# A change to a kernel

A Trainium2 kernel in Tile. Each change is traced through the code before it is run; then its result is given, and at the end why.

## The inputs

From the reference program:

~~~python
D_MODEL = 1024
BATCH = 1
SEQ = 512
DEPTH = 1
HEAD_DIM = 64
H_NSA = 4
H_DIL = 6
H_SB = 6
DIL_PAIRS = ((128, 1), (512, 4), (2048, 16))
N_DIL_GROUPS = len(DIL_PAIRS)
H_PER_DIL = H_DIL // N_DIL_GROUPS
CMP_LEN = 32
CMP_STRIDE = 16
CMP_HIDDEN = 128
SEL_BLOCK = 64
SEL_TOPK = 16
WIN_NSA = 512
Q_BLOCK = 128
D_FF = 4 * D_MODEL
N_SOFTMAX_HEADS = H_NSA + H_DIL
RMS_EPS = 1e-6
NEG_INF = -1e30
FORCE_BONUS = 1e4
NSA_Q_W = H_NSA * HEAD_DIM
NSA_KV_W = 6 * HEAD_DIM
NSA_GATE_W = 3 * H_NSA
DIL_W = 3 * H_DIL * HEAD_DIM
SB_W = 3 * H_SB * HEAD_DIM
D_PROJ = NSA_Q_W + NSA_KV_W + NSA_GATE_W + DIL_W + SB_W
PROJ_SPLITS = (NSA_Q_W, NSA_Q_W + NSA_KV_W, NSA_Q_W + NSA_KV_W + NSA_GATE_W,
               NSA_Q_W + NSA_KV_W + NSA_GATE_W + DIL_W)
D_CAT = (H_NSA + H_PER_DIL + H_SB) * HEAD_DIM
DEPTH_2 = 2
CHUNK = 64
N_MIXERS = 2
RWKV_HEAD = 64
RWKV_HEADS = D_MODEL // RWKV_HEAD
DECAY_LORA = 64
AAA_LORA = 64
MV_LORA = 32
GATE_LORA = 160
GN_EPS = 64e-5
CONV_WIDTH = 31
def setup_inputs(seed=0):
    out = dict(first_inputs(seed))
    for name, value in second_inputs(seed + 1).items():
        if name != "x":
            out[name + "_2"] = value
    return out
def setup_inputs(seed=0):
    import zlib
    import numpy as np
    out = dict(_drawn_inputs(seed))
    spreads = {}
    factors = {'norm_mix': 3.493,
     'qk_gain_nsa': 8.0,
     'qk_gain_dil': 8.0,
     'cmp_pe': 2.995,
     'mem_norm_g_2': 8.0,
     'norm_xattn_g_2': 8.0,
     'rwkv_w1_2': 3.434,
     'rwkv_w2_2': 3.43,
     'rwkv_ln_g_2': 3.316,
     'rwkv_ln_b_2': 8.0,
     'conv_b_in_2': 7.59,
     'conv_dw_b_2': 4.285,
     'conv_ln_g_2': 2.875,
     'conv_ln_b_2': 8.0,
     'conv_b_out_2': 5.16}
    for name, (base, spread) in spreads.items():
        noise = np.random.default_rng([zlib.crc32(name.encode()), seed]).standard_normal(out[name].shape)
        drawn = base * np.exp(spread * noise) if base else spread * noise
        out[name] = jnp.asarray(drawn.astype(out[name].dtype))
    for name, factor in factors.items():
        out[name] = (out[name] * factor).astype(out[name].dtype)
    return out
~~~

## The kernel

This version passes the check below. Parts that the changes do not touch are left out, as marked.

~~~python
import numpy as np
from contextlib import ExitStack
import concourse.bacc as bacc
import concourse.bass as bass
import concourse.tile as tile
from concourse import mybir
from concourse.bass_utils import run_bass_kernel_spmd
F32 = mybir.dt.float32
F32R = mybir.dt.float32r
BF = mybir.dt.bfloat16
AF = mybir.ActivationFunctionType
ALU = mybir.AluOpType
AX = mybir.AxisListType
PSUM = bass.MemoryType.PSUM
P = 128
S = 512
D = 1024
KT = 8
NEG = -1e30
def fm(v):
    return np.asarray(v).reshape(-1, P).T
def pack(w, nb, kb=8):
    K, N = w.shape
    return w.reshape(K // (P * kb), kb, P, N // nb, nb).transpose(0, 3, 2, 1, 4).reshape(
        K // (P * kb), N // nb, P, kb * nb)
def consts():
# ... lines 27 to 46 left out
    out["has_cmp"] = (t[:, :, 0] >= 31) * 1.0
    pp, cc = p % 64, c % 64
    for i in range(6):
        m = 1 << i
        out[f"lv{i}"] = ((p // 64 == c // 64) & (pp // (2 * m) == cc // (2 * m)) & (pp // m % 2 == 1)
                         & (cc // m % 2 == 0)) * 1.0
    out["ones64"] = ((p // 64) == (c // 64)) * 1.0
    out["m_rw"] = np.where(c < 64, cc > pp, cc >= pp) * 1.0
    out["two_i"] = 2.0 * (p == c)
    out["ctr64"] = 1.0 * (p == c) - out["blk64"]
    return {k: np.ascontiguousarray(v, dtype=np.float32) for k, v in out.items()}
BF_CONSTS = ("m_causal", "m_strict", "m_band", "m4", "m4c", "m16", "m16c") + tuple(f"lv{i}" for i in range(6))
def slopes():
    i = np.arange(1, 11, dtype=np.float32)
    return np.exp2(-8.0 * i / 10).astype(np.float32)
def host(inp):
# ... lines 63 to 66 left out
    cols, at = [], {}
    def vec(name, m):
        m = np.asarray(m, np.float32)
        at[name] = (sum(q.shape[1] for q in cols), m.shape[1])
        cols.append(m)
    vec("norm_mix", fm(inp["norm_mix"][0]))
    vec("norm_mlp", fm(inp["norm_mlp"][0]))
# ... lines 74 to 121 left out
    a["conv_out"] = pack(b["conv_w_out"][0], 256)[0]
    r = {k[5:]: v[0] for k, v in b.items() if k.startswith("rwkv_") and v.shape[0]}
    for i in range(6):
        vec(f"mu{i}", fm(r["mu"][i]))
# ... lines 126 to 145 left out
class K:
    def __init__(self, ctx, tc, I, at):
        self.tc, self.nc, self.I, self.at = tc, tc.nc, I, at
        nc = self.nc
        e = lambda **k: ctx.enter_context(tc.tile_pool(**k))
        self.pool = lambda s, **k: s.enter_context(tc.tile_pool(reuse_waits="tile", **k))
# ... lines 152 to 154 left out
        self.vecs = self.cp.tile([P, I["vecs"].shape[1]], F32, name="vecs")
# ... lines 156 to 161 left out
        call = self.cp.tile([P, nf], F32, name="call")
        nc.sync.dma_start(call, I["c_f32"][:, nbf:])
        ball = self.cp.tile([P, nbf], BF, name="ball")
        with tc.tile_pool(name="ctmp", bufs=1, reuse_waits="tile") as tp:
            raw = tp.tile([P, nbf], F32, name="craw")
# ... lines 167 to 174 left out
        for k in ("ident", ):
            b = self.cp.tile([P, P], BF, name="b_" + k)
            nc.vector.tensor_copy(b, self.c[k])
            self.c["b_" + k] = b
        for k in ("negtri", "negone"):
            b = self.cp.tile([P, P], F32R, name="r_" + k)
# ... lines 181 to 183 left out
        for i, (key, v) in enumerate(((1e-6, 1e-6), (64e-5, 64e-5), (1e-5, 1e-5), ("lnh", -np.log(2.0)),
                                      ("lnk", 14 * np.log(2.0)))):
            t = self.cp.tile([P, 1], F32, name=f"eps{i}")
# ... lines 187 to 189 left out
    def tables(self, after):
        with self.tc.issue_after(after.ins):
            self.nc.scalar.preload_act_table_set("natural_log_exp_and_others")
    def v(self, name, i=0, rows=slice(0, P)):
        o, n = self.at[name]
        return self.vecs[rows, o + i:o + i + 1]
    def load_x(self, src):
        self.xs_ = ExitStack()
        xp = self.pool(self.xs_, name="x", bufs=1, side="right")
        self.x = []
        for k in range(KT):
            x = xp.tile([P, S], F32, name=f"x{k}")
            self.nc.sync.dma_start(x, src[k])
            self.x.append(x)
    def spill_x(self):
        d = self.tc.dram_tile([KT, P, S], F32, name="x_spill")
        for k in range(KT):
            self.nc.sync.dma_start(d[k], self.x[k])
        self.xs_.close()
        return d
    def psum(self, s, n, name="mm"):
        self.mm = self.pool(s, name=name, bufs=n, space=PSUM)
    def wpool(self, s):
        self.wr = self.pool(s, name="wr", bufs=2)
        self.wh = self.pool(s, name="wh", bufs=2)
    def weights(self, src, n):
        nc = self.nc
        w = src.shape[-1]
        raw = self.wr.tile([P, w], F32, name="raw")
        nc.sync.dma_start(raw, src)
        hi = self.wh.tile([P, w], F32R, name="whi")
        lo = self.wh.tile([P, w], F32R, name="wlo")
        nc.scalar.copy(hi, raw)
        nc.vector.tensor_tensor(lo, raw, hi.bitcast(F32), op=ALU.subtract)
        return hi.rearrange("p (k n) -> p k n", n=n), lo.rearrange("p (k n) -> p k n", n=n)
    def split(self, pool, src, tag, gain=None, shape=None, bufs=None):
        nc = self.nc
        hi = pool.tile(shape or [P, S], F32R, name=tag + "h", bufs=bufs)
        lo = pool.tile(shape or [P, S], F32R, name=tag + "l", bufs=bufs)
        if gain is None:
            nc.scalar.copy(hi, src)
            nc.vector.tensor_tensor(lo, src, hi.bitcast(F32), op=ALU.subtract)
        else:
            nc.scalar.activation(hi, src, AF.Copy, scale=gain)
            nc.vector.scalar_tensor_tensor(lo, src, gain, hi.bitcast(F32), op0=ALU.mult, op1=ALU.subtract)
        return hi, lo
    def mm3(self, ps, wh, wl, xh, xl, start, stop):
        nc = self.nc
        nc.tensor.matmul(ps, wl, xh, start=start, stop=False)
        nc.tensor.matmul(ps, wh, xl, start=False, stop=False)
        nc.tensor.matmul(ps, wh, xh, start=False, stop=stop)
    def lin_fm(self, w, xs, m, n=P, order=None, nt=S):
        ps = self.mm.tile([P, S], F32, name="ps")[:, :nt]
        wh, wl = w
        last = len(xs) - 1
        for k, (xh, xl) in enumerate(xs):
            kk = order[k] if order else k
            self.mm3(ps, wh[:, kk, m * P:m * P + n], wl[:, kk, m * P:m * P + n], xh, xl, k == 0, k == last)
        return ps
    def lin_tm(self, w, xs, i, n):
        ps = self.mm.tile([P, S], F32, name="ps")
        wh, wl = w
        last = len(xs) - 1
        s = slice(i * P, i * P + P)
        for k, (xh, xl) in enumerate(xs):
            self.mm3(ps[:, :n], xh[:, s], xl[:, s], wh[:, k, :n], wl[:, k, :n], k == 0, k == last)
        return ps[:, :n]
    def rstd_from(self, pool, ps, tag, n=S, eps=1e-6, out=None, scale=1.0, bias="lnh"):
        nc = self.nc
        t = pool.tile([P, n], F32, name=tag + "_t", bufs=1)
        nc.scalar.activation(t, ps, AF.Ln, scale=scale, bias=self.epsc[eps] if eps else 0.0)
        h = pool.tile([P, n], F32, name=tag + "_h", bufs=1)
        nc.scalar.activation(h, t, AF.Exp, scale=-0.5, bias=self.epsc[bias])
        t = pool.tile([P, n], F32, name=tag + "_t", bufs=1)
# ... lines 264 to 271 left out
    def rms(self, tiles, tag="rms", n=S, pool=None):
        nc = self.nc
        out = (pool or self.st).tile([P, n], F32, name=tag)
        with ExitStack() as s:
            self.rms_(self.pool(s, name=tag + "_p", bufs=1), tiles, tag, n, out)
        return out
    def rms_(self, pool, tiles, tag, n, out):
        nc = self.nc
        acc = None
        for k, x in enumerate(tiles):
            q = pool.tile([P, n], F32, name=tag + ("_q" if k else "_a"), bufs=2 if k else 1)
# ... lines 283 to 287 left out
        ps = self.mm.tile([P, S], F32, name="ps")
        nc.tensor.matmul(ps[:, :n], self.c["ones_d"], acc, start=True, stop=True)
        self.rstd_from(pool, ps[:, :n], tag, n, out=out)
def first_block(ctx, k):
# ... lines 292 to 299 left out
    psc = k.mm.tile([P, S], F32, name="ps")
    for i in range(4):
        nc.tensor.transpose(psc[:, i * P:i * P + P], rstd[:, i * P:i * P + P], c["ident"])
    rcol = keep.tile([P, 4], F32, name="rcol")
    nc.vector.tensor_copy(rcol, psc.rearrange("p (i q) -> p i q", q=P)[:, :, 0])
    qa = keep.tile([66, 10, S], F32, name="qa")
    ka = keep.tile([66, 8, S], F32, name="ka")
    kc = keep.tile([66, 32], F32, name="kc")
# ... lines 308 to 310 left out
    stk = [keep.tile([P, S], F32, name=f"stk{i}") for i in range(2)]
    V = keep.tile([P, 4, 896], F32, name="V")
    gl = keep.tile([P, 4, 12], F32, name="gl")
    sq = [keep.tile([P, S], F32, name=f"sq{i}") for i in range(3)]
    sk = [keep.tile([P, S], F32, name=f"sk{i}") for i in range(3)]
    with ExitStack() as s1:
# ... lines 317 to 320 left out
        def qknorm(ps, gains, outs, scale=1.0):
            raw = tp.tile([P, S], F32, name="raw_qk")
            nc.vector.tensor_tensor(raw, ps, rstd, op=ALU.mult)
            s = tp.tile([P, S], F32, name="sq_qk", bufs=1)
            nc.scalar.activation(s, raw, AF.Square)
            ms = k.mm.tile([P, S], F32, name="ps")
            nc.tensor.matmul(ms, c["blk64"], s, start=True, stop=True)
            y = k.rstd_from(tp, ms, "qkn")
            for h in range(2):
                r = slice(64 * h, 64 * h + 64)
                nc.vector.scalar_tensor_tensor(outs[h], raw[r], gains[h], y[r], op0=ALU.mult, op1=ALU.mult)
        gq = keep.tile([P, 2], F32, name="gq")
# ... lines 333 to 373 left out
    def finish(o, i):
        cat[i] = cp.tile([P, S], F32, name=f"cat{i}")
        nc.scalar.copy(cat[i], o)
    ap = e(s1, name="fb_sb", bufs=1)
    for pr in range(3):
        o = op.tile([P, S], F32, name="o")
        for h in range(2):
# ... lines 381 to 383 left out
            for j in (3, 2, 1, 0):
                n = S - P * j
                z = sp.tile([P, S], F32, name="s")
                nc.tensor.matmul(z[:, :n], sk[pr][r, j * P:j * P + P], sq[pr][r, j * P:], start=True, stop=False)
                nc.tensor.matmul(z[:, :P], c["b_ident"], c["m_strict"], start=False, stop=True)
                t = ap.tile([P, S], F32, name="sb_t")
# ... lines 390 to 392 left out
                g = ap.tile([P, S], F32, name=f"sb_g{j}")
                nc.vector.tensor_tensor(g[:, :n], z[:, :n], t[:, :n], op=ALU.max)
                gh = ap.tile([P, S], F32R, name=f"sb_h{j}", bufs=1)
                gw = ap.tile([P, S], F32R, name=f"sb_l{j}", bufs=1)
                if n > P:
                    nc.scalar.copy(gh[:, :n], g[:, :n])
                    nc.vector.tensor_tensor(gw[:, :n], g[:, :n], gh[:, :n].bitcast(F32), op=ALU.subtract)
                spl.append((j, g, gh, gw))
                for jj, gg, ggh, ggw in spl:
                    m = S - P * jj
# ... lines 403 to 410 left out
                a = ap.tile([P, S], F32, name="sb_a")
# ... lines 412 to 418 left out
    gate = keep.tile([P, 4, 12], F32, name="gate")
    k.tables(nc.scalar.activation(gate, gl, AF.Sigmoid))
    gcv = gate.rearrange("p i (h b) -> p i h b", b=3)
    gcm = keep.tile([P, 4, 4], F32, name="gcm")
    for i in range(4):
        nc.vector.tensor_scalar(gcm[:, i], gcv[:, i, :, 0], c["has_cmp"][:, i:i + 1], None, op0=ALU.mult)
    w2 = ap.tile([P, 2, 64], F32, name="cw2", bufs=1)
    nc.sync.dma_start(w2.rearrange("p a b -> p (a b)"), k.I["cmp_w2"])
    hid = []
    for j in range(2):
        rhs = c1.tile([P, 16, 32], F32, name="c_rhs")
# ... lines 430 to 435 left out
        ps = k.mm.tile([P, S], F32, name="ps")
        for l in range(16):
            if l % 8 == 0:
                w1 = c1.tile([P, 8, P], F32, name="cw1", bufs=2)
                nc.sync.dma_start(w1.rearrange("p b c -> p (b c)"), k.I["cmp_w1"][:, (j * 16 + l) * P:(j * 16 + l + 8) * P])
            nc.tensor.matmul(ps[:, :31], w1[:, l % 8], rhs[:, l, :31], start=(l == 0), stop=(l == 15))
        h = ap.tile([P, 32], F32, name="c_hid")
        act = nc.scalar.activation(h[:, :31], ps[:, :31], AF.Gelu_apprx_tanh)
        if j:
            k.tables(act)
        hid.append(h)
    s1.close()
    ps = k.mm.tile([P, S], F32, name="ps")
    nc.tensor.matmul(ps[:64, :31], w2[:, 0], hid[0][:, :31], start=True, stop=True)
    kraw = ap.tile([64, 32], F32, name="c_kraw", bufs=1)
    nc.scalar.copy(kraw[:, :31], ps[:64, :31])
    ksq = ap.tile([64, 32], F32, name="c_ksq", bufs=1)
    nc.scalar.activation(ksq[:, :31], ps[:64, :31], AF.Square)
    ps = k.mm.tile([P, S], F32, name="ps")
# ... lines 455 to 458 left out
    ps = k.mm.tile([P, S], F32, name="ps")
    nc.tensor.matmul(ps[:31, :64], hid[1][:, :31], w2[:, 1], start=True, stop=True)
    vc = ap.tile([32, 64], F32, name="vc", bufs=1)
    nc.scalar.copy(vc[:31], ps[:31, :64])
    ps = k.mm.tile([P, S], F32, name="ps")
# ... lines 464 to 467 left out
    sc = ap.tile([P, 4, 4, 32], F32, name="c_s", bufs=1)
# ... lines 469 to 471 left out
    cm = ap.tile([P, 16], F32, name="c_m", bufs=1)
# ... lines 473 to 476 left out
    cl = ap.tile([P, 16], F32, name="c_l", bufs=1)
# ... lines 478 to 482 left out
    def softmax_branch(q, kk, masks, nm=None, probs=None):
        pass
    def transpose_pv(probs, o, r, vsl, starts, stop):
        js = sorted({j for _, j in probs}, reverse=True)
        for j in js:
            qs = [i for i in range(4) if (i, j) in probs]
            lo, n = qs[0], len(qs)
            pt = sp.tile([P, S], F32, name="s")
            for i in qs:
                nc.tensor.transpose(pt[:, (i - lo) * P:(i - lo) * P + P], probs[i, j], c["ident"])
            pts = ap.tile([P, S], F32, name="pts", bufs=3)
            eng = nc.scalar.copy if (j % 2 == 0) else nc.vector.tensor_copy
            eng(pts[:, :n * P], pt[:, :n * P])
            nc.tensor.matmul(o[r, lo * P:(lo + n) * P], V[:, j, vsl], pts[:, :n * P],
                             start=starts and j == js[0], stop=stop and j == js[-1], skip_group_check=True)
    for pr in range(2):
        o = op.tile([P, S], F32, name="o")
        for hh in range(2):
            h = 2 * pr + hh
            r = hs[hh]
            pt = sp.tile([P, S], F32, name="s")
            for i in range(4):
                nc.tensor.transpose(pt[:31, i * P:i * P + P], sc[:, h, i, :31], c["ident"])
            pts = ap.tile([P, S], F32, name="pts", bufs=3)
            nc.scalar.copy(pts[:31], pt[:31])
            nc.tensor.matmul(o[r], vc[:31], pts[:31], start=True, stop=True)
            for br in range(2):
                probs = {}
                nm = ap.tile([P, 4], F32, name="nm")
                l = ap.tile([P, 4], F32, name="l")
                p = [ap.tile([P, (i + 1) * P], F32, name=f"p{i}") for i in range(4)]
                for i in range(4):
                    n = (i + 1) * P
                    z = sp.tile([P, S], F32, name="s")
# ... lines 517 to 529 left out
    o = op.tile([P, S], F32, name="o")
    mk = [("m_causal", "m_band"), ("m4c", "m4"), ("m16c", "m16")]
    for hh in range(2):
        r = hs[hh]
        pr_ = [{}, {}, {}]
        for i in range(4):
            zs = []
            nm = ap.tile([P, 4], F32, name="nm3")
            l = ap.tile([P, 4], F32, name="l3")
            for g in range(3):
# ... lines 540 to 542 left out
                z = sp.tile([P, S], F32, name="s")
# ... lines 544 to 548 left out
                nc.vector.tensor_reduce(nm[:, g:g + 1], z[:, :n], axis=AX.X, op=ALU.max)
                zs.append((z, lo, nb))
            nc.vector.tensor_reduce(nm[:, 3:4], nm[:, 0:3], axis=AX.X, op=ALU.max, negate=True)
            ps_ = []
            for g in range(3):
                z, lo, nb = zs[g]
                p = ap.tile([P, nb * P], F32, name=f"d{g}_{i}", bufs=1)
                nc.scalar.activation(p, z[:, :nb * P], AF.Exp, bias=nm[:, 3:4], accum_out=l[:, g:g + 1])
                ps_.append(p)
            nc.vector.tensor_reduce(l[:, 3:4], l[:, 0:3], axis=AX.X, op=ALU.add)
            nc.vector.reciprocal(l[:, 3:4], l[:, 3:4])
# ... lines 560 to 579 left out
def residual(k, blocks, xs, order=None, bias=None):
    nc = k.nc
    for b in range(4):
        w = k.weights(blocks[b], 256)
        for m in range(2):
            ps = k.lin_fm(w, xs, m, order=order)
            i = 2 * b + m
            if bias:
                nc.vector.scalar_tensor_tensor(k.x[i], ps, k.v(bias, i), k.x[i], op0=ALU.add, op1=ALU.add)
            else:
                nc.vector.tensor_tensor(k.x[i], ps, k.x[i], op=ALU.add)
def mlp(k):
    nc, tc = k.nc, k.tc
    with ExitStack() as s1:
# ... lines 594 to 600 left out
        for ch in range(4):
            hid = []
            for b in range(4):
                w = k.weights(k.I["w_up"][ch * 4 + b], 256)
                for m in range(2):
                    ps = k.lin_fm(w, xs, m)
                    t = tp.tile([P, S], F32, name="ht")
                    nc.vector.scalar_tensor_tensor(t, ps, 0.0, rstd, op0=ALU.max, op1=ALU.mult)
                    f = 2 * b + m
                    q = tp.tile([P, S], F32, name="hq")
                    nc.scalar.activation(q, t, AF.Square)
                    hid.append(k.split(hp, q, f"hid{f}"))
            residual(k, k.I["w_down"][ch * 4:ch * 4 + 4], hid)
def mem_kv(k, l, out):
    nc, tc = k.nc, k.tc
    with ExitStack() as s1:
        xp = k.pool(s1, name="mk_x", bufs=1)
        m = []
        for i in range(KT):
            t = xp.tile([P, 256], F32, name=f"mem{i}")
            nc.sync.dma_start(t, k.I["mem"][i])
            m.append(t)
        rstd = k.rms(m, "mrms", 256, xp)
        psc = k.mm.tile([P, S], F32, name="ps")
        for i in range(2):
            nc.tensor.transpose(psc[:, i * P:i * P + P], rstd[:, i * P:i * P + P], k.c["ident"])
        rcol = xp.tile([P, 2], F32, name="mrcol")
# ... lines 628 to 630 left out
        vh = out.tile([P, 2, D], F32R, name="vmh")
        vl = out.tile([P, 2, D], F32R, name="vml")
        tp = k.pool(s1, name="mk_t", bufs=2)
        for b in range(8):
            w = k.weights(k.I[f"xkv{l}"][b], 256)
            for j in range(2):
                t = tp.tile([P, 256], F32, name="kvt")
                if b < 4:
                    ps = k.lin_fm(w, xs, j, nt=256)
                    nc.vector.tensor_tensor(t, ps, rstd, op=ALU.mult)
                    km.append(k.split(out, t, f"km{2 * b + j}", shape=[P, 256]))
                else:
                    ps = k.lin_tm(w, xs, j, 256)
# ... lines 644 to 648 left out
def xattn(k, l):
    nc, tc, c = k.nc, k.tc, k.c
    with ExitStack() as s1:
# ... lines 652 to 658 left out
        with ExitStack() as s2:
# ... lines 660 to 663 left out
            for h in range(4):
                w = k.weights(k.I[f"xq{l}"][h], 256)
                q = []
                for m in range(2):
                    ps = k.lin_fm(w, xs, m)
                    t = qp.tile([P, S], F32, name="qt", bufs=1)
                    nc.vector.scalar_tensor_tensor(t, ps, 0.0625, rstd, op0=ALU.mult, op1=ALU.mult)
                    q.append(k.split(qp, t, f"q{m}"))
                nm = qp.tile([P, 4], F32, name="xnm")
                l_ = qp.tile([P, 4], F32, name="xl")
                pt = [sp.tile([P, S], F32, name="xpt", tag="xpt", bufs=2) for _ in range(2)]
                for i in range(4):
                    z = sp.tile([P, 256], F32, name="xz", tag="xz", bufs=2)
# ... lines 677 to 681 left out
                    p = qp.tile([P, 256], F32, name="xp")
# ... lines 683 to 685 left out
                    for m in range(2):
                        nc.tensor.transpose(pt[m][:, t], p[:, m * P:m * P + P], c["ident"])
                pp = [k.split(qp, pt[m], f"xpp{m}", bufs=1) for m in range(2)]
                for d in range(2):
                    o = sp.tile([P, S], F32, name="xo", tag="xo", bufs=1)
                    cs = slice(h * 256 + d * P, h * 256 + d * P + P)
                    for m in range(2):
                        k.mm3(o, vh[:, m, cs], vl[:, m, cs], pp[m][0], pp[m][1], m == 0, m == 1)
                    os.append(k.split(op, o, f"xo{2 * h + d}"))
        residual(k, k.I[f"xo{l}"], os)
def ffn(k, l):
    nc, tc = k.nc, k.tc
    with ExitStack() as s1:
# ... lines 699 to 705 left out
        us = [[tp.tile([P, S + 2], F32, name=f"u{m}_{i}", bufs=1) for i in range(2)] for m in range(2)]
# ... lines 707 to 710 left out
        for nk in (8, 8, 6):
            hid = []
            for i in range(nk):
                w = k.weights(k.I[f"ffn_in{l}"][f], 256)
                cv = []
                for m in range(2):
# ... lines 717 to 720 left out
                    t = tp.tile([P, S], F32, name=f"cv{m}")
                    nc.scalar.activation(t, u[:, 2:], AF.Copy, scale=d(2))
                    nc.vector.scalar_tensor_tensor(t, u[:, 1:S + 1], d(1), t, op0=ALU.mult, op1=ALU.add)
                    nc.vector.scalar_tensor_tensor(t, u[:, 0:S], d(0), t, op0=ALU.mult, op1=ALU.add)
                    cv.append(t)
                nc.scalar.activation(cv[0], cv[0], AF.Silu)
                nc.vector.tensor_tensor(cv[1], cv[0], cv[1], op=ALU.mult)
                hid.append(k.split(hp, cv[1], f"hid{i}"))
                f += 1
            if nk == 8:
# ... lines 731 to 733 left out
def conformer(k):
    nc, tc, c = k.nc, k.tc, k.c
    W = 31
    with ExitStack() as s1:
# ... lines 738 to 740 left out
        conv = [cp.tile([P, S], F32, name=f"conv{m}") for m in range(KT)]
        with ExitStack() as s2:
# ... lines 743 to 746 left out
            ub = [tp.tile([P, S + W - 1], F32, name=f"ub{i}", bufs=1) for i in range(3)]
            for u in ub:
                nc.vector.memset(u[:, 0:W - 1], 0.0)
            for m in range(KT):
                w = k.weights(k.I["conv_in"][m], 256)
                ps = k.lin_fm(w, xs, 1)
                sg = tp.tile([P, S], F32, name="sg")
# ... lines 754 to 756 left out
                t = tp.tile([P, S], F32, name="t1")
# ... lines 758 to 766 left out
        mean = tp.tile([P, S], F32, name="mean")
        for i in range(2):
            acc = tp.tile([P, S], F32, name="cacc")
            for m in range(KT):
                if i:
                    nc.vector.tensor_tensor(conv[m], conv[m], mean, op=ALU.subtract)
                    q = tp.tile([P, S], F32, name="csq", bufs=2)
# ... lines 774 to 780 left out
            ps = k.mm.tile([P, S], F32, name="ps")
# ... lines 782 to 786 left out
        for m in range(KT):
            t = tp.tile([P, S], F32, name="cy", bufs=2)
            nc.vector.scalar_tensor_tensor(t, conv[m], k.v("conv_ln_g", m), rs, op0=ALU.mult, op1=ALU.mult)
            nc.scalar.activation(t, t, AF.Silu, bias=k.v("conv_ln_b", m))
            ys.append(k.split(tp, t, f"cys{m}"))
        residual(k, k.I["conv_out"], ys, bias="conv_b_out")
def final(k, out):
    nc = k.nc
    with ExitStack() as s1:
        k.psum(s1, 2)
        tp = k.pool(s1, name="fin", bufs=3)
        rstd = k.rms(k.x)
        for i in range(KT):
            t = tp.tile([P, S], F32, name="fo")
            nc.vector.scalar_tensor_tensor(t, k.x[i], k.v("final_norm", i), rstd, op0=ALU.mult, op1=ALU.mult)
            nc.sync.dma_start(out[i], t)
NCH = 8
DEC = float(np.exp(-0.5))
def rwkv(k):
    nc, tc, c = k.nc, k.tc, k.c
    scr = tc.dram_tile([KT, P, 6, S], F32, name="rk_scr")
    with ExitStack() as s1:
        k.psum(s1, 6)
        hp = k.pool(s1, name="rk_h", bufs=1)
        h = [hp.tile([P, S + 1], F32, name=f"h{m}") for m in range(KT)]
        omu = hp.tile([P, 48], F32, name="omu")
        o0, _ = k.at["mu0"]
        nc.vector.tensor_scalar(omu, k.vecs[:, o0:o0 + 48], -1.0, 1.0, op0=ALU.mult, op1=ALU.add)
        scm = hp.tile([P, NCH, 64], F32, name="scm")
# ... lines 816 to 824 left out
        def mix(i):
            out = []
            for m in range(KT):
                t = tp.tile([P, S], F32, name="mx")
                nc.gpsimd.tensor_scalar(t, h[m][:, 0:S], k.v(f"mu{i}", m), None, op0=ALU.mult)
                nc.vector.scalar_tensor_tensor(t, h[m][:, 1:], omu[:, i * 8 + m:i * 8 + m + 1], t, op0=ALU.mult, op1=ALU.add)
                out.append(k.split(mp, t, f"mx{m}"))
            return out
        def put(j, m):
            return tp.tile([P, S], F32, name="ev", bufs=3)
        def stored(j, m, t):
            nc.sync.dma_start(scr[m, :, j], t)
        def big(i, nm, j):
            xs = mix(i)
            for b in range(4):
                w = k.weights(k.I[nm][b], 256)
                for m in range(2):
                    ps = k.lin_fm(w, xs, m)
                    t = put(j, 2 * b + m)
                    (nc.scalar.copy if m else nc.vector.tensor_copy)(t, ps)
                    stored(j, 2 * b + m, t)
        rows = (slice(0, 64), slice(64, P))
        def lora(j):
# ... lines 848 to 852 left out
            la = tp.tile([P, S], F32, name="la", bufs=1)
            lh = tp.tile([P, S], F32R, name="lah", bufs=1)
            ll = tp.tile([P, S], F32R, name="lal", bufs=1)
# ... lines 856 to 858 left out
            for m in range(KT):
                ps = k.mm.tile([P, S], F32, name="ps")
# ... lines 861 to 863 left out
                if j == 0:
                    sg = tp.tile([P, S], F32, name="sg")
# ... lines 866 to 870 left out
        def gates():
# ... lines 872 to 875 left out
            for m in range(2):
                ps = k.lin_fm(w, xs, m)
                t = tp.tile([P, S], F32, name="sg")
                act = nc.scalar.activation(t, ps, AF.Sigmoid)
                gs.append(k.split(tp, t, ("la", "lb")[m], bufs=1))
            k.tables(act)
            for m in range(KT):
# ... lines 883 to 896 left out
    with ExitStack() as s1:
# ... lines 898 to 901 left out
        for m in range(KT):
            z = zp.tile([P, S], F32, name="z", bufs=3)
            nc.sync.dma_start(z, zscr[m])
            zs.append(k.split(zp, z, f"zs{m}"))
        residual(k, k.I["r_w_o"], zs)
def rwkv_core(k, scr, zscr):
# ... lines 908 to 911 left out
    with ExitStack() as s1:
        cp = k.pool(s1, name="rc_c", bufs=1)
        pp = k.pool(s1, name="rc_p", bufs=2)
        hp = k.pool(s1, name="rc_h", bufs=4)
        vp = k.pool(s1, name="rc_v", bufs=2)
# ... lines 917 to 920 left out
        pt = k.pool(s1, name="rc_pt", bufs=4, space=PSUM)
        pc = k.pool(s1, name="rc_pc", bufs=1, space=PSUM)
        py = k.pool(s1, name="rc_py", bufs=2, space=PSUM)
        NZ = 4
        N_ = [cp.tile([P, 4, P], F32, name=f"N{i}") for i in range(NZ)]
        for n in N_:
            for u in range(4):
                nc.vector.tensor_scalar(n[:, u], c["ident"], -1.0, None, op0=ALU.mult)
        Z_ = [[cp.tile([P, 4, P], BF, name=f"Z{l}_{i}") for l in range(5)] for i in range(2)]
        for i in range(2):
            for l in range(5):
                for u in range(4):
                    nc.gpsimd.tensor_copy(Z_[i][l][:, u], c["b_ident"])
        mrw = c["m_rw"]
        bid = c["b_ident"]
        ide = c["ident"]
        two_i = c["two_i"].unsqueeze(1).to_broadcast([P, 4, P])
        one_i = ide.unsqueeze(1).to_broadcast([P, 4, P])
        e1s = [cp.tile([P, NCH, 65], F32, name=f"e1_{i}") for i in range(2)]
        for e in e1s:
            nc.gpsimd.memset(e[:, :, 0:1], 1.0)
        def prep(p, PL):
            pg = pp.tile([P, 4, S], F32, name="pg")
            nc.sync.dma_start(pg, scr[p, :, 0:4])
            vv = pp.tile([P, S], F32, name="vv", bufs=4)
            nc.sync.dma_start(vv, scr[p, :, 4])
            cs, av, kv, rv = [pg[:, j] for j in range(4)]
            e1 = e1s[p % 2]
            nc.scalar.activation(e1[:, :, 1:], v3(cs), AF.Exp, scale=-DEC)
            e3 = cs
            nc.scalar.activation(e3, cs, AF.Exp, scale=DEC)
            AR = pp.tile([P, NCH, 2, 64], F32, name="AR", bufs=2)
            BK = pp.tile([P, NCH, 2, 64], F32, name="BK", bufs=2)
            nc.gpsimd.tensor_tensor(AR[:, :, 1], v3(rv), e1[:, :, 1:], op=ALU.mult)
            kk = ep.tile([P, S], F32, name="kk")
            nc.scalar.activation(kk, kv, AF.Copy, scale=k.v("r_k_k", p))
            sq = ep.tile([P, S], F32, name="q0")
            nc.scalar.activation(sq, kk, AF.Square)
            ps = mm.tile([P, S], F32, name="ps")
            nc.tensor.matmul(ps, c["ones64"], sq, start=True, stop=True)
            n2 = sq
            nc.vector.tensor_scalar(n2, ps, 1e-24, None, op0=ALU.max)
            y = k.rstd_from(ep, n2, "q", eps=0.0, scale=2.0 ** 30, bias="lnk")
            nc.vector.tensor_tensor(kk, kk, y, op=ALU.mult)
            nc.vector.scalar_tensor_tensor(AR[:, :, 0], v3(kk), -1.0, e1[:, :, 0:64], op0=ALU.mult, op1=ALU.mult)
            t = ep.tile([P, S], F32, name="q0")
            nc.gpsimd.tensor_tensor(t, kk, av, op=ALU.mult)
            nc.gpsimd.tensor_tensor(BK[:, :, 0], v3(t), v3(e3), op=ALU.mult)
            t = ep.tile([P, S], F32, name="q1")
            nc.vector.tensor_scalar(t, av, -1.0, k.v("r_k_a", p), op0=ALU.add, op1=ALU.mult)
            nc.vector.scalar_tensor_tensor(t, t, 1.0, kv, op0=ALU.add, op1=ALU.mult)
            nc.gpsimd.tensor_tensor(BK[:, :, 1], v3(t), v3(e3), op=ALU.mult)
            bo = pp.tile([P, S], F32, name="bo", bufs=4)
            nc.vector.scalar_tensor_tensor(bo, rv, k.v("r_r_k", p), t, op0=ALU.mult, op1=ALU.mult)
            ps = mm.tile([P, S], F32, name="ps")
            nc.tensor.matmul(ps, c["ones64"], bo, start=True, stop=True)
            nc.vector.tensor_tensor(bo, ps, vv, op=ALU.mult)
            for j in range(2):
                nc.gpsimd.tensor_copy(PL[:, j, p % 2], e1[hs[j], :, 64])
            return AR, BK, vv, bo
        count = [0]
        def unit(ops, hf, pr, UV, XV):
            AR, BK, vv, _ = ops
            N, Z = N_[count[0] % NZ], Z_[count[0] % 2]
            count[0] += 1
            ME = hp.tile([P, 2, 4, P], F32, name="ME")
            RB = hp.tile([64, 2, 4, 64], F32, name="RB")
            def psum():
                return pt.tile([P, 4, P], F32, name="pt")
            for j in range(2):
                a = psum()
                for u in range(4):
                    ch = 4 * hf + u
                    nc.tensor.matmul(a[:, u], BK[hs[j], ch].rearrange("p a b -> p (a b)"),
                                     AR[hs[j], ch].rearrange("p a b -> p (a b)"), start=True, stop=True)
                nc.sync.dma_start(ME[0:64, j], AR[hs[j], 4 * hf:4 * hf + 4].rearrange("p c a b -> p c (a b)"))
                nc.vector.copy_predicated(N[hs[j], :, hs[j]],
                                          mrw[0:64, 0:64].bitcast(I32).unsqueeze(1).to_broadcast([64, 4, 64]),
                                          a[0:64, :, 0:64])
                nc.vector.tensor_tensor(ME[64:P, j], a[64:P], mrw[64:P].unsqueeze(1).to_broadcast([64, 4, P]), op=ALU.mult)
                nc.vector.tensor_tensor(RB[:, j], a[0:64, :, 64:], mrw[0:64, 64:].unsqueeze(1).to_broadcast([64, 4, 64]), op=ALU.mult)
            yield
            Nb = tp.tile([P, 4, P], BF, name="Nb", bufs=4)
            nc.vector.tensor_copy(Nb, N)
            Nr = tp.tile([P, 4, P], F32R, name="Nr", bufs=4)
            nc.scalar.copy(Nr, N)
            BT = hp.tile([P, 4, P], F32, name="BT")
            ps = psum()
            for u in range(4):
                nc.tensor.transpose(ps[:, u], BK[:, 4 * hf + u].rearrange("p a b -> p (a b)"), ide)
            nc.scalar.copy(BT, ps)
            ps = psum()
            for u in range(2):
                nc.tensor.transpose(ps[:, u], vv[:, hf * 256 + u * P:hf * 256 + u * P + P], ide)
            for u in range(2):
                src = ps[hs[u], 0:2].rearrange("p c (j i) -> p c j i", j=2)
                nc.scalar.copy(UV[64:P, u:4:2, :, pr], src)
                nc.gpsimd.tensor_copy(XV[64:P, u:4:2, :, pr], UV[64:P, u:4:2, :, pr])
            def prod(lhs, rhs):
                o = psum()
                for u in range(4):
                    nc.tensor.matmul(o[:, u], lhs[:, u] if len(lhs.shape) == 3 else lhs,
                                     rhs[:, u] if len(rhs.shape) == 3 else rhs, start=True, stop=True)
                return o
            def turned(t):
                o = psum()
                for u in range(4):
                    nc.tensor.transpose(o[:, u], t[:, u].bitcast(F32), ide)
                return o
            def keep(o, dt=F32R):
                t = tp.tile([P, 4, P], dt, name="qr" if dt != BF else "qb", bufs=8)
                nc.scalar.copy(t, o)
                return t
            T, Tt = bid, bid
            for l in range(5):
                yield
                z = prod(Nb, T)
                nc.vector.copy_predicated(Z[l], c[f"lv{l}"].bitcast(I16).unsqueeze(1).to_broadcast([P, 4, P]), z)
                yield
                if l == 0:
                    T = Z[0]
                else:
                    T = keep(prod(Tt, Z[l]), F32R if l == 4 else BF)
                if l == 4:
                    yield
                Tt = keep(turned(T)) if l == 4 else keep(prod(Z[l], Tt), BF)
            yield
            z = prod(Nr, T)
            Z5 = tp.tile([P, 4, P], F32R, name="qr", bufs=8)
            nc.vector.tensor_tensor(Z5, z, two_i, op=ALU.add)
            yield
            T = keep(prod(Tt, Z5))
            yield
            Tt = keep(turned(T))
            z = prod(N, T.bitcast(F32))
            E = tp.tile([P, 4, P], F32R, name="qr", bufs=8)
            nc.vector.tensor_tensor(E, z, one_i, op=ALU.add)
            yield
            z = prod(E, Tt)
            T2t = hp.tile([P, 4, P], F32, name="T2t")
            nc.vector.tensor_tensor(T2t, z, Tt.bitcast(F32), op=ALU.add)
            return ME, RB, BT, T2t
        def units(*args):
            gens, out = [unit(*a) for a in args], [None] * len(args)
            while None in out:
                for i, g in enumerate(gens):
                    try:
                        next(g)
                    except StopIteration as e:
                        out[i] = e.value
                yield
            return out
        def chain(hf, us, UV, XV, XN, PL, yps):
            with tc.high_priority(PRI):
                for u in range(4):
                    ch = 4 * hf + u
                    pb = pc.tile([P, 8, 64], F32, name="pc")
                    gp, up, xp = pb[:, 0:2], pb[:, 2:4], pb[0:64, 4:8]
                    for pr in range(2):
                        for j in range(2):
                            nc.tensor.matmul(gp[hs[j], pr], us[pr][0][:, j, u, 0:64], XV[:, u, j, pr], start=True, stop=True)
                    G = tp.tile([P, 2, 64], F32, name="G")
                    nc.scalar.copy(G, gp)
                    for pr in range(2):
                        nc.tensor.matmul(up[:, pr], us[pr][3][:, u], G[:, pr], start=True, stop=True)
                    for j in range(2):
                        nc.vector.tensor_copy(UV[0:64, u, j], up[hs[j]])
                    dst = XV[0:64, u + 1] if u < 3 else (XN[0:64, 0] if XN is not None else None)
                    if dst is not None:
                        for pr in range(2):
                            for j in range(2):
                                nc.tensor.matmul(xp[:, 2 * j + pr], us[pr][2][:, u, hs[j]], UV[:, u, j, pr], start=True, stop=True)
                        nc.vector.tensor_tensor(dst.rearrange("p a b d -> p (a b) d"), xp, XV[0:64, u].rearrange("p a b d -> p (a b) d"), op=ALU.add)
                        nc.vector.tensor_tensor(dst, dst, PL[:, :, :, ch].unsqueeze(3).to_broadcast([64, 2, 2, 64]), op=ALU.mult)
                    for pr in range(2):
                        ME, RB, _, _ = us[pr]
                        for j in range(2):
                            o = yps[pr][hs[j], ch * 64:ch * 64 + 64]
                            nc.tensor.matmul(o, XV[:, u, j, pr], ME[:, j, u, 64:], start=True, stop=False)
                            nc.tensor.matmul(o, UV[0:64, u, j, pr], RB[:, j, u], start=False, stop=True)
        def post(p, yps, bo):
            gt = qp.tile([P, S], F32, name="gt")
            nc.sync.dma_start(gt, scr[p, :, 5])
            y = qp.tile([P, S], F32, name="y", bufs=2)
            nc.scalar.copy(y, yps)
            d = mm.tile([P, S], F32, name="ps")
            nc.tensor.matmul(d, c["ctr64"], y, start=True, stop=True)
            nc.scalar.copy(y, d)
            q = qp.tile([P, S], F32, name="q")
            nc.scalar.activation(q, y, AF.Square)
            ps = mm.tile([P, S], F32, name="ps")
            nc.tensor.matmul(ps, c["blk64"], q, start=True, stop=True)
            rs = k.rstd_from(qp, ps, "o", eps=64e-5)
            nc.vector.scalar_tensor_tensor(y, y, k.v("r_ln_g", p), rs, op0=ALU.mult, op1=ALU.mult)
            nc.vector.scalar_tensor_tensor(y, y, k.v("r_ln_b", p), bo, op0=ALU.add, op1=ALU.add)
            nc.gpsimd.tensor_tensor(y, gt, y, op=ALU.mult)
            nc.sync.dma_start(zscr[p], y)
        def vtile(nm):
            return vp.tile([P, 4, 2, 2, 64], F32, name=nm)
        PRI = 3000
        HALF = 8
        quads, running, ready = [], [], {}
        def advance(n):
            for _ in range(n):
                for g, gen in list(running):
                    try:
                        next(gen)
                    except StopIteration as e:
                        ready[g] = e.value
                        running.remove((g, gen))
        def begin(g):
            q, hf = g // 2, g % 2
            if hf == 0:
                PL = pp.tile([64, 2, 2, NCH], F32, name="PL")
                quads.append((PL, [prep(2 * q + i, PL) for i in range(2)]))
            UV, XV = vtile("UV"), vtile("XV")
            vs[g] = UV, XV
            running.append((g, units(*[(quads[q][1][i], hf, i, UV, XV) for i in range(2)])))
        vs = {}
        begin(0)
        advance(HALF)
        begin(1)
        for g in range(KT):
            q, hf = g // 2, g % 2
            while g not in ready:
                advance(1)
            if hf == 0:
                nc.vector.memset(vs[g][1][0:64, 0], 0.0)
                yps = [py.tile([P, S], F32, name="y") for _ in range(2)]
            chain(hf, ready[g], *vs[g], vs[g + 1][1] if hf == 0 else None, quads[q][0], yps)
            if g + 2 < KT:
                begin(g + 2)
            if hf == 1:
                for i in range(2):
                    post(2 * q + i, yps[i], quads[q][1][i][3])
def build(tc, I, O, at, parts=("first", "rwkv", "x0", "f0", "conf", "x1", "f1", "final")):
    with ExitStack() as ctx:
        k = K(ctx, tc, I, at)
        steps = {"first": lambda: first_block(ctx, k), "rwkv": lambda: rwkv(k), "x0": lambda: xattn(k, 0),
                 "f0": lambda: ffn(k, 0), "conf": lambda: conformer(k), "x1": lambda: xattn(k, 1),
                 "f1": lambda: ffn(k, 1), "final": lambda: final(k, O["out"])}
        for p in parts:
            steps[p]()
        if "final" not in parts:
            for i in range(KT):
                tc.nc.sync.dma_start(O["out"][i], k.x[i])
        k.xs_.close()
def kernel(**inputs):
    arrays, at = host(inputs)
    nc = bacc.Bacc("TRN2", target_bir_lowering=False, num_devices=1)
    I = {n: nc.dram_tensor(n, a.shape, F32, kind="ExternalInput").ap() for n, a in arrays.items()}
    O = {"out": nc.dram_tensor("out", (KT, P, S), F32, kind="ExternalOutput").ap()}
    with tile.TileContext(nc) as tc:
        build(tc, I, O, at)
    r = run_bass_kernel_spmd(nc, [arrays], core_ids=[0])
    return np.ascontiguousarray(np.asarray(r.results[0]["out"]).reshape(D, S).T[None])
~~~

## The check

Each version is built for the chip and then run in the instruction-level simulator with its race detector on. The run must end, and the outputs must be finite and agree with the reference within bounds. A version can fail by a data race, a semaphore race, a deadlock, NaN or inf, wrong values, a read of memory that it has not written, or a refusal by the build. The simulator fills memory that was never written with NaN and refuses most reads of bytes that still belong to an earlier tile. Tile gives a tile its slot at its first write; tiles of one tag take their slots in the order in which the code first writes them, while other ready work may be reordered; a deadlock over slots is found when the kernel is built.

## Change 1, to the kernel above

~~~diff
--- before.py
+++ after.py
@@ -1118,7 +1118,7 @@
         def vtile(nm):
             return vp.tile([P, 4, 2, 2, 64], F32, name=nm)
         PRI = 3000
-        HALF = 8
+        HALF, EARLY = 8, 2
         quads, running, ready = [], [], {}
         def advance(n):
             for _ in range(n):
@@ -1128,18 +1128,21 @@
                     except StopIteration as e:
                         ready[g] = e.value
                         running.remove((g, gen))
+        def operands(q):
+            PL = pp.tile([64, 2, 2, NCH], F32, name="PL")
+            quads.append((PL, [prep(2 * q + i, PL) for i in range(2)]))
         def begin(g):
             q, hf = g // 2, g % 2
-            if hf == 0:
-                PL = pp.tile([64, 2, 2, NCH], F32, name="PL")
-                quads.append((PL, [prep(2 * q + i, PL) for i in range(2)]))
             UV, XV = vtile("UV"), vtile("XV")
             vs[g] = UV, XV
             running.append((g, units(*[(quads[q][1][i], hf, i, UV, XV) for i in range(2)])))
         vs = {}
+        operands(0)
         begin(0)
         advance(HALF)
         begin(1)
+        advance(EARLY)
+        operands(1)
         for g in range(KT):
             q, hf = g // 2, g % 2
             while g not in ready:
@@ -1153,6 +1156,9 @@
             if hf == 1:
                 for i in range(2):
                     post(2 * q + i, yps[i], quads[q][1][i][3])
+                if q + 2 < KT // 2:
+                    advance(EARLY)
+                    operands(q + 2)
 def build(tc, I, O, at, parts=("first", "rwkv", "x0", "f0", "conf", "x1", "f1", "final")):
     with ExitStack() as ctx:
         k = K(ctx, tc, I, at)
~~~

### Trace

1. The diff, in order.
- `HALF, EARLY = 8, 2` adds one Python constant.
- `operands(q)` takes over the allocation of `PL` and the two `prep` calls. Pool `pp` tags touched are `PL`, `pg`, `AR`, `BK` (2 slots each), `vv` and `bo` (4 each). Also touched are the `e1s` tiles, `ep` tiles, `mm` tag `ps` and `scr[p]`.
- `begin(g)` loses that block and still indexes `quads[q]`.
- Before the loop, `operands(0)` now precedes `begin(0)`. After `begin(1)` come `advance(EARLY)` and `operands(1)`.
- At the end of an odd `g`, after `post`, `advance(EARLY)` and `operands(q + 2)` run if `q + 2 < KT // 2`.

2. Does `quads[q]` exist whenever `begin` uses it? `operands(0)` and `operands(1)` run before the loop. With `KT // 2` = 4, the tail runs at g=1 (q=0, `operands(2)`) and g=3 (q=1, `operands(3)`). At g=5, 4 < 4 is false. `begin(4)` is called at g=2 and `begin(6)` at g=4, each after its append. Appends come in the order 0, 1, 2, 3, so the list index matches q, and `prep` covers p = 0..7 once each. `advance` binds its own local `g`, so the loop's `g` and `q` survive. Closed by `if q + 2 < KT // 2:`.

3. Length of a unit, needed for every overlap below. `unit` has one yield after the first stage. Five levels give two yields each, with one more at `l == 4`, making 11. Four more follow, so there are 16 in all. The 17th `next` ends the unit. `units` yields once more after both have ended, so `ready[g]` appears on the 18th advance. Steps by number:
- Step 1 holds the `AR`/`BK` matmuls and the `ME` DMA.
- Step 2 holds the `BK` and `vv` transposes and the `UV`/`XV` copies.
- Step 3 writes `Z[0]`, and step 5 reads it last, as `T = Z[0]`.
- Level l writes `Z[l]` at step 3+2l and reads it at the next step.

4. The new schedule. g0 gets 8 advances; `begin(1)`; two more bring g0 to 10 and g1 to 2. `operands(1)` follows. At loop g=0, 8 more bring g0 to 18 and g1 to 10; then `chain(0)` and `begin(2)`. At g=1, 8 more bring g1 to 18 and g2 to 8; then `chain(1)`, `begin(3)` and two posts. The tail then brings g2 to 10 and g3 to 2, before `operands(2)`. At g=2, 8 more bring g2 to 18 and g3 to 10. The last pair starts g7 at g=5 with g6 at 8; no tail runs, and g=6 needs 10 advances. The old code had g1 at 10 when g0 reached 18 as well, so the emission of units relative to each other and to chains is identical. Only the `prep` blocks have moved.

5. `AR` and `BK` have two slots, which one quad fills. Does `operands(1)` evict a tile that still has a later reader? `prep(2)` takes the slot of `prep(0)`, and `prep(3)` that of `prep(1)`. The readers of quad 0 are g0 and g1. `AR` is read at step 1, by the matmuls and by `nc.sync.dma_start(ME[0:64, j], AR[...])`. `BK` is last read at step 2, in `nc.tensor.transpose(ps[:, u], BK[:, 4 * hf + u]...)`. `operands(1)` is traced with g1 at exactly 2, so every reader has been emitted. One advance fewer would have left the `BK` transpose behind the new allocation. For `operands(2)`, quad 1's readers g2 and g3 stand at 10 and 2. For `operands(3)`, g4 and g5 stand at 10 and 2. The line that closes it is `advance(EARLY)` ahead of each later `operands`.

6. `vv` has 4 slots, so quads q and q+1 coexist. `prep(4)` takes quad 0's slot, whose readers are the `bo` product in `prep` and step 2 of g0 and g1, all long emitted. `pg` has 2 slots and every reader (`cs`, `av`, `kv`, `rv`) is inside its own `prep`, so the third `pg` waits only on earlier code.

7. `bo` lives until `post`. With 4 slots, quads 0 and 1 fill them from `operands(1)` onward. Would quad 2's `bo` evict quad 0's before its use? At g=1 the two `post(2 * q + i, yps[i], quads[q][1][i][3])` calls come before `operands(q + 2)` in the same branch. Their read `op1=ALU.add` with `bo` therefore precedes the eviction. At g=3 the same order frees quad 1's tiles for quad 3.

8. `PL` has `pp`'s two slots. `operands(1)` puts quad 1 in the second while quad 0 is in use. Quad 2's first write, `nc.gpsimd.tensor_copy(PL[:, j, p % 2], ...)` from p=4, needs slot 0, last read by `chain(1)` at u=2. `chain(1)` stands earlier in iteration g=1. At g=3, `chain(3)` likewise precedes `operands(3)`. Both halves of `PL` (p % 2 = 0, 1) are written by the pair of preps before any chain reads them.

9. `e1s[p % 2]` is one fixed tile per parity, and its column 0 stays 1.0 because `prep` writes only `e1[:, :, 1:]`. `AR`, BK's scale path and the `PL` copies read it inside the same `prep`; chains read `PL`, not `e1`. An earlier `prep` therefore overwrites nothing that a later-traced chain needs. Tile's access history orders the write after the earlier reads.

10. Persistent `N_` and `Z_`. `count` gives g0 units 0 and 1, g1 units 2 and 3, so `Z_[count % 2]` is shared by neighbouring g. The offsets from step 4 are 8 and 10. `Z[0]` is live over steps 3 to 5 and later levels over two steps, so a neighbour eight behind writes after the last read. `N_` repeats every second g, and g has reached `ready` before `begin(g + 2)`. The extra `advance` does not alter these offsets.

11. `UV`, `XV` and the four-slot `hp` tiles. g3's first writes now fall in the tail at g=1. They take g1's slots, whose last readers are in `chain(1)`, already emitted above. `ME`, `RB`, `BT` and `T2t` hold two units of two g, and the same order frees them. `XV` rows 0:64 of g3 come from `chain(2)`, rows 64:128 from step 2, so both halves are written before `chain(3)`.

12. Deadlock over slots. Every moved tile takes a slot whose accessors all stand earlier in the code (steps 5 to 8), and first writes within a tag keep code order, so the earliest pending instruction can always proceed. `chain`'s high priority can pull its work forward, but its private `pc` tile and its data also depend only on earlier code. The declarations of `ep`, `mm` and `qp` are in left-out lines; `prep` and `post` keep their own allocation sequences inside them.

13. Hardware legality and space. No operand, engine, shape or tile size is new, and no pool has more slots. PSUM use keeps tags `ps`, `pt`, `pc` and `y` as they were. GpSimd still touches only SBUF, consistent with the PSUM page of the Trainium skill, which says it cannot reach PSUM. The arithmetic performed on each p is unchanged.

14. Weighing. No fault was found. The riskiest new access is the early overwrite of `AR`/`BK` by `operands(q + 1)` while the second half of quad q is being solved. It is closed by `advance(EARLY)` with `EARLY` = 2, which emits exactly the two steps that read those tiles. The next riskiest, `bo`, is closed by `post` standing above `operands(q + 2)`. The forecast is a pass.

Verdict before the run: it passes the check (chance of passing: 95 in 100).

### Result

The version passed the check.

## Why change 1 passed

A near version deadlocked:

~~~text
DeadlockException: Deadlock detected!
Tile gt_8274 (needed by I-8275, InstDMACopy from kernel.py::1103) is waiting for a slot of tag 'gt' (without tag= or offset=, a tile's tag is its name) of pool 'rc_q' (bufs=1); all of that tag's slots are held by gt_8251.
Tile bo_8204 (needed by I-8205, InstTensorScalarPtr from kernel.py::974) is waiting for a slot of tag 'bo' (without tag= or offset=, a tile's tag is its name) of pool 'rc_p' (bufs=4); all of that tag's slots are held by bo_6875, bo_6915, bo_7258, bo_7298.
[cut]
~~~

From that version to this one:

~~~diff
--- before.py
+++ after.py
@@ -1154,10 +1154,10 @@
             if g + 2 < KT:
                 begin(g + 2)
-                if hf == 1 and q + 2 < KT // 2:
-                    advance(EARLY)
-                    operands(q + 2)
             if hf == 1:
                 for i in range(2):
                     post(2 * q + i, yps[i], quads[q][1][i][3])
+                if q + 2 < KT // 2:
+                    advance(EARLY)
+                    operands(q + 2)
 def build(tc, I, O, at, parts=("first", "rwkv", "x0", "f0", "conf", "x1", "f1", "final")):
     with ExitStack() as ctx:
~~~

`bo` in pool `rc_p` has 4 slots, two per quad. Once `operands(1)` has run, quads 0 and 1 hold all of them. Quad 2's `prep` needs a slot that frees only after `post` has read quad 0's `bo` in `op0=ALU.add, op1=ALU.add`. Here both `post` calls stand above `operands(q + 2)`, so the release never waits on code written after the request.

In the near version `operands(q + 2)` stood above the posts. The message shows the result: `bo_8204` waits while `bo_6875`, `bo_6915`, `bo_7258` and `bo_7298` hold every slot, and `gt_8274`, a `post` tile, waits on `gt_8251` in a tag with `bufs=1`. The first `post` is therefore unfinished too.

The listing is cut before the link that closes the cycle. Likely it is tag `ps`: `prep` takes one after writing `bo`, `post` takes its own for `d`, and tiles of one tag are first written in code order. So `post` queues behind the blocked `prep`.

The other reused tiles hold: `AR` and `BK` are last read in a unit's first two steps, which `advance(EARLY)` emits beforehand, and `PL` is last read in the chain above. The deciding rule is the stated slot order, together with the message.

On a chip. No chip run of this version is shown, and a pass in the simulator leaves that open.

The trace in hindsight. The forecast was right. Step 7 decided it: `post` reads `bo` above `operands(q + 2)`, and four slots hold exactly two quads, which the near version's four holders confirm. Step 14 ranked `AR`/`BK` first and `bo` second; the near run broke on `bo`.

Two statements are false. In step 9: "`AR`, BK's scale path and the `PL` copies read it". `BK` is scaled by `e3`, the exponential written over `cs`, so only `AR` and the `PL` copies read `e1`. The conclusion there stands. Step 11 says that rows 0:64 of g3's `XV` come from `chain(2)`, so that both halves are written before `chain(3)`. `chain(2)` writes only the part at `u` = 0, through `XN[0:64, 0]`; `chain(3)` writes the other three itself, through `XV[0:64, u + 1]`, each before it reads it, so no unwritten read follows. The 16 yields, 18 advances and the 10/2 offsets recount correctly.

Step 12 left the declarations of `ep`, `mm` and `qp` unseen. The pass settles that no slot cycle arises through them in this build.

To carry over. When operand preparation is moved ahead to a later stage, check that the last reader of each tile whose slots it reuses stands earlier in the code, since a reader written after the request can be queued behind it through another shared tag.
